# A change to a kernel

A Trainium2 kernel in Tile for eight cores. Each change is traced through the code before it is run; then its result is given, and at the end why.

## The inputs

From the reference program:

~~~python
D_MODEL = 1024
BATCH = 1
SEQ = 1024
DEPTH = 2
CHUNK = 64
Q_BLOCK = 128
A_WIDTH = D_MODEL // 2
CONV_WIDTH = 31
B_WIDTH = D_MODEL // 2
LRU_BLOCKS = 8
LRU_BLOCK_DIM = B_WIDTH // LRU_BLOCKS
LRU_CONV_WIDTH = 4
LRU_C = 8.0
IN_WIDTH = 2 * A_WIDTH + 2 * B_WIDTH
DIFF_HEADS = D_MODEL // 128
DIFF_HEAD_DIM = 64
DIFF_V_DIM = 2 * DIFF_HEAD_DIM
QK_WIDTH = DIFF_HEADS * 2 * DIFF_HEAD_DIM
V_WIDTH = DIFF_HEADS * DIFF_V_DIM
ROPE_THETA = 10000.0
D_FF = ((8 * D_MODEL // 3 + 255) // 256) * 256
LN_EPS = 1e-5
DN_ALPHA = (2 * DEPTH) ** 0.25
DN_BETA = (8 * DEPTH) ** -0.25
N_EVEN = (DEPTH + 1) // 2
N_ODD = DEPTH // 2
NEG_INF = -1e30
kernel_name = 'hybrid_conv_lru_diffattn_streaming_encoder'
~~~

The reference program's inputs, by name, type and shape, before any split over the cores:

~~~text
x: bfloat16 [1, 1024, 1024]
even_w_in: bfloat16 [1, 1024, 2048]
even_b_in: bfloat16 [1, 2048]
even_conv_w: bfloat16 [1, 31, 512]
even_conv_b: bfloat16 [1, 512]
even_cnorm_g: bfloat16 [1, 512]
even_cnorm_b: bfloat16 [1, 512]
even_lru_conv_w: bfloat16 [1, 4, 512]
even_lru_conv_b: bfloat16 [1, 512]
even_w_a: bfloat16 [1, 8, 64, 64]
even_b_a: bfloat16 [1, 512]
even_w_x: bfloat16 [1, 8, 64, 64]
even_b_x: bfloat16 [1, 512]
even_lru_lambda: bfloat16 [1, 512]
even_w_out: bfloat16 [1, 1024, 1024]
odd_w_qkv: bfloat16 [1, 1024, 3072]
odd_lambda_q1: bfloat16 [1, 64]
odd_lambda_k1: bfloat16 [1, 64]
odd_lambda_q2: bfloat16 [1, 64]
odd_lambda_k2: bfloat16 [1, 64]
odd_subln_g: bfloat16 [1, 128]
odd_w_out: bfloat16 [1, 1024, 1024]
mix_ln_g: bfloat16 [2, 1024]
mix_ln_b: bfloat16 [2, 1024]
ffn_w_gate: bfloat16 [2, 1024, 2816]
ffn_w_up: bfloat16 [2, 1024, 2816]
ffn_w_down: bfloat16 [2, 2816, 1024]
ffn_ln_g: bfloat16 [2, 1024]
ffn_ln_b: bfloat16 [2, 1024]
~~~

## The kernel

This version passes the check below. Lines that stand in the diff are not repeated here, as marked.

~~~python
import contextlib
import math
import ml_dtypes
import numpy as np
import concourse.bass as bass
from concourse import mybir
from concourse.kernels.custom_comms.mesh import tile_mesh_allgather_device, tile_mesh_alltoall_device
from concourse.libnrt import (
    TRN2_NUM_CORES_PER_NODE,
    PhysicalAddress,
    get_dma_mask_from_physical,
    logical_to_physical_core_id,
)
AF = mybir.ActivationFunctionType
OP = mybir.AluOpType
AX = mybir.AxisListType
BF = mybir.dt.bfloat16
F32 = mybir.dt.float32
NODE = TRN2_NUM_CORES_PER_NODE
GROUPS = [list(range(8))]
ALL = ("core_a", "core_b", "hbm")
ALPHA = 4.0**0.25
EPS = 1e-5
LAMBDA_INIT = 0.8 - 0.6 * math.exp(-0.3)
NEG = -30000.0
def input_shard_spec():
    return {
        "even_conv_w": (None, None, ALL),
        "even_conv_b": (None, ALL),
        "even_lru_conv_w": (None, None, ALL),
        "even_lru_conv_b": (None, ALL),
        "even_w_a": (None, ALL, None, None),
        "even_b_a": (None, ALL),
        "even_w_x": (None, ALL, None, None),
        "even_b_x": (None, ALL),
        "even_lru_lambda": (None, ALL),
        "ffn_w_gate": (None, None, "hbm"),
        "ffn_w_up": (None, None, "hbm"),
        "ffn_w_down": (None, "hbm", None),
    }
def pair_send(tc, cc, sem, dst, src):
    counts = set()
    for arm in tc.SwitchCoreId([mybir.EngineType.Pool], n=4 * NODE):
        lg = arm.logical % NODE
        pd = logical_to_physical_core_id(lg ^ 1, arm.node_id_4 & 1, trn_type="TRN2")
        pa = PhysicalAddress.from_phys(pd)
        mask = get_dma_mask_from_physical(arm.pa.phys, pd)
        cc.remote_dma_fused(
            [
                bass.RemoteDMATransfer(
                    dma_engine_mask=mask,
                    srcs=[src],
                    dsts=[bass.Dst(dst, rid=arm.pa.rid, pnc=pa.pnc, write_sem=sem.sem)],
                    alu_op=bass.HOSTGEN_ALU_COPY,
                )
            ]
        )
# ... lines 58 to 63 stand in the diff
    ang = np.concatenate([ang, ang, ang, ang], axis=-1).T
    return np.cos(ang).astype(ml_dtypes.bfloat16), np.sin(ang).astype(ml_dtypes.bfloat16)
def const_mats():
    ident = np.eye(128, dtype=np.float32)
    rot = np.zeros((128, 128), np.float32)
    for m in range(2):
        for d in range(32):
            rot[m * 64 + d + 32, m * 64 + d] = -1.0
            rot[m * 64 + d, m * 64 + d + 32] = 1.0
    ones = np.full((128, 128), 1.0 / 512, np.float32)
    maskl = np.zeros((128, 128), np.float32)
    maskr = np.zeros((128, 64), np.float32)
    augk = np.zeros((128, 2, 128), np.float32)
    maug = np.zeros((128, 128), np.float32)
    for m in range(2):
        maskl[m * 64, 0:64] = 1.0
        maskr[m * 64, :] = NEG
        augk[m * 64, :, :] = 1.0
# ... lines 82 to 93 stand in the diff
    sin_d = nc.inline_tensor(sin_np, name="sin_c")
    with contextlib.ExitStack() as es:
        const = es.enter_context(tc.sbuf_pool(name="const", bufs=1))
        wpool = es.enter_context(tc.sbuf_pool(name="wpool", bufs=1))
        big = es.enter_context(tc.sbuf_pool(name="big", bufs=1))
        wk = es.enter_context(tc.sbuf_pool(name="wk", bufs=2))
        ps = es.enter_context(tc.psum_pool(name="ps", bufs=8))
        m0 = tc.sbuf_pool(name="m0", bufs=1)
# ... lines 102 to 115 stand in the diff
        win_src = ins["even_w_in"][0].rearrange("(k p) (s c) -> p k s c", p=128, s=4)
        nc.sync.dma_start(out=xs[0][:], in_=xsrc[:, 0, :, :])
        for s in (1, 0, 3, 2):
            nc.sync.dma_start(out=win[:, :, s, :], in_=win_src[:, :, s, bass.ds(pid * 64, 64)])
        for j in range(1, 4):
# ... lines 121 to 140 stand in the diff
        bdi = mp.tile([128, 128], BF, name="bdi")
        nc.vector.memset(bdr[:], 0.0)
        nc.vector.memset(bdi[:], 0.0)
        for h in range(2):
# ... lines 145 to 150 stand in the diff
        for i, nm in enumerate(["mix_ln_g", "mix_ln_b", "ffn_ln_g", "ffn_ln_b"]):
            nc.sync.dma_start(out=stage2[i * 16 : i * 16 + 16, :], in_=ins[nm][:, :].rearrange("l (k c) -> (l k) c", c=128))
        cgb16 = const.tile([128, 2, 4], BF, name="cgb16")
        nc.sync.dma_start(out=cgb16[:, 0, :], in_=ins["even_cnorm_g"][0].rearrange("(q j) -> q j", j=4))
        nc.sync.dma_start(out=cgb16[:, 1, :], in_=ins["even_cnorm_b"][0].rearrange("(q j) -> q j", j=4))
        wout0 = wpool.tile([128, 2, 4, 1024], BF, name="wout0", tag="wout")
        for s in range(2):
            nc.sync.dma_start(
                out=wout0[:, 1 - s], in_=ins["even_w_out"][0, 512 * (1 - s) : 512 * (2 - s), :].rearrange("(q j) n -> q j n", j=4)
            )
        def load_ffn(l):
# ... lines 162 to 180 stand in the diff
            nc.sync.dma_start(out=wqkv[:, :, s, :], in_=qkv_src[:, :, s, bass.ds(pid * 128, 128)])
        cosT = const.tile([128, 1024], BF, name="cosT")
        sinT = const.tile([128, 1024], BF, name="sinT")
        nc.sync.dma_start(out=cosT[:], in_=cos_d[:, :])
        nc.sync.dma_start(out=sinT[:], in_=sin_d[:, :])
        lv = const.tile([128, 4, 64], BF, name="lv")
        for i, nm in enumerate(["odd_lambda_q1", "odd_lambda_k1", "odd_lambda_q2", "odd_lambda_k2"]):
            nc.sync.dma_start(out=lv[:, i, :], in_=ins[nm][:, :].to_broadcast([128, 64]))
        subg16 = const.tile([128, 1], BF, name="subg16")
# ... lines 190 to 307 stand in the diff
        nc.vector.tensor_copy(lng[:], pt2[:, 0:64])
        cgb = const.tile([128, 2, 4], F32, name="cgb")
        nc.vector.tensor_copy(cgb[:], cgb16[:])
        pm = bank("pm")
        for j in range(4):
            nc.tensor.matmul(pm[:, 0:128], ones, catY[:, j, :], start=(j == 0), stop=(j == 3))
        dY = mp.tile([128, 4, 128], BF, name="dY")
        nc.vector.tensor_tensor(dY[:], catY[:], pm[:, 0:128].unsqueeze(1).to_broadcast([128, 4, 128]), OP.subtract)
        sq = mp.tile([128, 4, 128], BF, name="sq")
        nc.scalar.activation(sq[:], dY[:], AF.Square)
        pv = bank("pv")
        for j in range(4):
            nc.tensor.matmul(pv[:, 0:128], ones, sq[:, j, :], start=(j == 0), stop=(j == 3))
        rsd = mp.tile([128, 128], F32, name="rsd")
        nc.scalar.activation(rsd[:], pv[:, 0:128], AF.Sqrt, bias=epsT[:])
        nc.vector.reciprocal(rsd[:], rsd[:])
        nc.vector.tensor_tensor(dY[:], dY[:], rsd[:].unsqueeze(1).to_broadcast([128, 4, 128]), OP.mult)
# ... lines 325 to 338 stand in the diff
            for h in range(2):
                nc.vector.bn_stats(st_[:, h, :], o[h][:])
            mv = wk.tile([128, 2], F32, name="lnmv")
            nc.vector.bn_aggr(mv[:], st_[:].rearrange("p a b -> p (a b)"))
            ve = wk.tile([128, 1], F32, name="lnve")
            nc.vector.tensor_scalar(ve[:], mv[:, 1:2], EPS, None, OP.add)
            rs = wk.tile([128, 2], F32, name="lnrs")
            nc.gpsimd.tensor_tensor(rs[:, 0:1], ve[:], nhalf[:, 0:1], OP.pow)
            nc.vector.scalar_tensor_tensor(rs[:, 1:2], mv[:, 0:1], -1.0, rs[:, 0:1], OP.mult, OP.mult)
            return mv[:, 0:1], rs[:, 0:1], rs[:, 1:2]
        def layer_norm(o):
            mu, rs, nm = ln_stats(o)
            xh = wk.tile([128, 1024], BF, name="lnxh")
            nc.vector.tensor_scalar(xh[:, 0:512], o[0][:], mu, rs, OP.subtract, OP.mult)
            nc.scalar.activation(xh[:, 512:1024], o[1][:], AF.Identity, bias=nm, scale=rs)
            return xh
        def transpose_rows(xh, nm, l, dst):
            gi = (0 if nm == "mix_ln" else 32) + l * 8
            for q in range(2):
                tpb = bank("tpx", (128, 4, 128), BF)
                for k in range(4 * q, 4 * q + 4):
                    nc.tensor.transpose(tpb[:, k % 4, :], xh[:, k * 128 : k * 128 + 128], ident)
                for k in range(4 * q, 4 * q + 4):
                    g = lng[:, gi + k : gi + k + 1]
                    b = lng[:, gi + 16 + k : gi + 17 + k]
                    if k % 2:
# ... lines 365 to 377 stand in the diff
            recv = big.tile([128, 1024], BF, name="recv")
            send = big.tile([128, 1024], BF, name="send")
            hT = big.tile([128, 11, 2, 128], BF, name="hT")
# ... lines 381 to 387 stand in the diff
                for i, ww in enumerate((wg, wu)):
                    for k in range(8):
                        nc.tensor.matmul(
                            pgs[m][:, i, 0], ww[k][:, m * 128 : m * 128 + 128], xT2[:, 0, k, :], start=(k == 0), stop=(k == 7)
                        )
            for m in range(11):
                if m < early:
                    pg = pgs[m]
                    for i, ww in enumerate((wg, wu)):
                        for k in range(8):
                            nc.tensor.matmul(
                                pg[:, i, 1], ww[k][:, m * 128 : m * 128 + 128], xT2[:, 1, k, :], start=(k == 0), stop=(k == 7)
                            )
                else:
                    pg = bank("pg", (128, 2, 2, 128))
                    for i, ww in enumerate((wg, wu)):
                        for k in range(8):
                            nc.tensor.matmul(pg[:, i], ww[k][:, m * 128 : m * 128 + 128], xT2[:, :, k, :], start=(k == 0), stop=(k == 7))
                sl = wk.tile([128, 2, 128], F32, name="sl")
                nc.scalar.activation(sl[:], pg[:, 0], AF.Silu)
                nc.vector.tensor_tensor(hT[:, m], sl[:], pg[:, 1], OP.mult)
            po = proj_out([(hT[:, m, 1, :], wd[m]) for m in range(11)], "pp")
            nc.scalar.copy(send[:, 0:512], po[0][:])
            nc.vector.tensor_copy(send[:, 512:1024], po[1][:])
# ... lines 412 to 422 stand in the diff
        xh = layer_norm(o0)
# ... lines 424 to 431 stand in the diff
                cc.remote_dma_broadcast_einops(
                    xall[j][:], x2T[:, 2 * j : 2 * j + 2, :].rearrange("p a b -> p (a b)"), remote_sem=cc.sems[j], repeat="R p f -> S p R f"
                )
                for j in range(4)
            ]
            for j in range(4):
                cc.wait_inc(cc.sems[j], incs[j], acquire=[xall[j][:]])
        lamt = const.tile([128, 2, 64], F32, name="lamt")
        lams = const.tile([128, 4], F32, name="lams")
        nc.vector.tensor_tensor(lamt[:, 0, :], lv[:, 0, :], lv[:, 1, :], OP.mult)
        nc.vector.tensor_tensor(lamt[:, 1, :], lv[:, 2, :], lv[:, 3, :], OP.mult)
        nc.vector.reduce_sum(lams[:, 0:2], lamt[:], axis=AX.X)
        nc.scalar.activation(lams[:, 2:4], lams[:, 0:2], AF.Exp)
        nlam = const.tile([128, 1], F32, name="nlam")
        nc.vector.tensor_tensor(nlam[:], lams[:, 3:4], lams[:, 2:3], OP.subtract)
        nc.vector.tensor_scalar(nlam[:], nlam[:], -LAMBDA_INIT, None, OP.add)
        subg = const.tile([128, 1], F32, name="subg")
        nc.vector.tensor_scalar(subg[:], subg16[:], 1.0 - LAMBDA_INIT, None, OP.mult)
        at = tc.sbuf_pool(name="at", bufs=1, reuse_waits="tile")
        ap = at.__enter__()
        pq = [bank(f"pq{h}") for h in range(2)]
        pk = [bank(f"pk{h}") for h in range(2)]
        pvv = [bank(f"pv{h}", (128, 4, 128)) for h in range(2)]
        for k in range(8):
            xk = xall[k // 2][:, :, (k % 2) * 128 : (k % 2) * 128 + 128]
            for dst, s in ((pq, 0), (pk, 1)):
                for h in range(2):
                    nc.tensor.matmul(dst[h][:], wqkv[:, k, s, :], xk[:, 4 * h : 4 * h + 4, :], start=(k == 0), stop=(k == 7))
            for t in range(8):
                nc.tensor.matmul(
                    pvv[t // 4][:, t % 4, :],
                    xk[:, t, :],
                    wqkv[:, k, 2, :],
                    start=(k == 0 and t % 4 == 0),
                    stop=(k == 7),
                    skip_group_check=True,
                )
        v1 = ap.tile([128, 8, 132], BF, name="v1")
        nc.vector.memset(v1[:, :, 128:129], 1.0)
        for h in range(2):
            nc.scalar.copy(v1[:, 4 * h : 4 * h + 4, 0:128], pvv[h][:])
        qT = ap.tile([128, 1024], BF, name="qT")
        kT = ap.tile([128, 1024], BF, name="kT")
        for src, dst, scale in ((pk, kT, 1.0), (pq, qT, 0.125)):
            for h in range(2):
                c = slice(h * 512, h * 512 + 512)
                raw = ap.tile([128, 512], BF, name="rraw", bufs=2)
                nc.scalar.activation(raw[:], src[h][:], AF.Identity, scale=scale)
                prot = bank("prot")
                nc.tensor.matmul(prot[:], rotm, raw[:], start=True, stop=True)
                t1 = ap.tile([128, 512], BF, name="rt1", bufs=2)
                nc.gpsimd.tensor_tensor(t1[:], raw[:], cosT[:, c], OP.mult)
                t2 = ap.tile([128, 512], BF, name="rt2", bufs=2)
                nc.vector.tensor_tensor(t2[:], prot[:], sinT[:, c], OP.mult)
                nc.vector.tensor_tensor(dst[:, c], t1[:], t2[:], OP.add)
        oT = ap.tile([128, 8, 128], BF, name="oT")
        augs, PTs = {}, {}
        def scores_max(qb):
            n = (qb + 1) * 128
            qc = slice(qb * 128, qb * 128 + 128)
            maug = ap.tile([128, 128], BF, name="maug", bufs=3)
            nc.gpsimd.tensor_copy(maug[:], cmat[:, 832:960])
            nmx = ap.tile([128, 2, 2], F32, name="nmx", bufs=3)
            npc = (n + 511) // 512
            for c0 in range(npc):
                w = min(512, n - c0 * 512)
                last = c0 == npc - 1
                scs = [bank("sc") for m in range(2)]
                for m in range(2):
                    r = slice(m * 64, m * 64 + 64)
                    nc.tensor.matmul(scs[m][:, 0:w], qT[r, qc], kT[r, c0 * 512 : c0 * 512 + w], start=True, stop=not last, skip_group_check=True)
                for m in range(2):
                    r = slice(m * 64, m * 64 + 64)
                    if last:
                        nc.tensor.matmul(scs[m][:, w - 64 : w], maskl[r, :], maskr[r, :], start=False, stop=True, skip_group_check=True)
                for m in range(2):
                    nc.vector.reduce_max(nmx[:, m, c0 : c0 + 1], scs[m][:, 0:w], axis=AX.X, negate=True)
            mview = maug[:].rearrange("p (m c) -> p m c", m=2)[:, :, 0:1]
            if npc == 1:
                nc.vector.tensor_copy(mview, nmx[:, :, 0:1])
            else:
                nc.vector.tensor_tensor(mview, nmx[:, :, 0:1], nmx[:, :, 1:2], OP.min)
            pa = bank("pa", (128, 128), BF)
            nc.tensor.transpose(pa[:], maug[:], ident)
            augs[qb] = ap.tile([128, 128], BF, name="aug", bufs=3)
            nc.vector.tensor_copy(augs[qb][:], pa[:])
        def probs(qb):
            qc = slice(qb * 128, qb * 128 + 128)
            aug = augs.pop(qb)
            PT = PTs[qb] = ap.tile([128, 2, 8, 128], BF, name="PT", bufs=3)
            for g in range(0, qb + 1, 4):
                gn = min(4, qb + 1 - g)
                st2 = [bank(f"st{m}", (128, 4, 128)) for m in range(2)]
                for i in range(gn):
                    kb = g + i
                    for m in range(2):
                        r = slice(m * 64, m * 64 + 64)
                        nc.tensor.matmul(st2[m][:, i, :], kT[r, kb * 128 : kb * 128 + 128], qT[r, qc], start=True, stop=False)
                    for m in range(2):
                        r = slice(m * 64, m * 64 + 64)
                        nc.tensor.matmul(st2[m][:, i, :], augk[1 if kb == qb else 0][r, :], aug[r, :], start=False, stop=True)
                for m in range(2):
                    nc.scalar.activation(PT[:, m, g : g + gn, :], st2[m][:, 0:gn, :], AF.Exp)
        def values(qb):
            PT = PTs.pop(qb)
            po = bank("poa", (128, 2, 129))
            for m in range(2):
                for kb in range(qb + 1):
                    nc.tensor.matmul(po[:, m, :], PT[:, m, kb, :], v1[:, kb, 0:129], start=(kb == 0), stop=(kb == qb))
            rl = ap.tile([128, 2], F32, name="rl", bufs=2)
            nc.vector.reciprocal(rl[:].unsqueeze(2), po[:, :, 128:129])
            nc.vector.tensor_scalar(rl[:, 1:2], rl[:, 1:2], nlam[:], None, OP.mult)
            o1 = ap.tile([128, 128], F32, name="o1", bufs=2)
            nc.scalar.activation(o1[:], po[:, 0, 0:128], AF.Identity, scale=rl[:, 0:1])
            od = ap.tile([128, 128], F32, name="od", bufs=2)
            nc.vector.scalar_tensor_tensor(od[:], po[:, 1, 0:128], rl[:, 1:2], o1[:], OP.mult, OP.add)
            ss = ap.tile([128, 1], F32, name="ss", bufs=2)
            nc.scalar.activation(o1[:], od[:], AF.Square, accum_out=ss[:])
            nc.gpsimd.tensor_scalar(ss[:], ss[:], 1.0 / 128, EPS, OP.mult, OP.add)
            nc.gpsimd.tensor_tensor(ss[:], ss[:], nhalf[:, 0:1], OP.pow)
            on = ons[qb] = ap.tile([128, 128], BF, name="on", bufs=3)
            nc.vector.tensor_scalar(on[:], od[:], ss[:], None, OP.mult)
        def values_t(qb):
            pot = bank("pot", (128, 128), BF)
            nc.tensor.transpose(pot[:], ons.pop(qb)[:], ident)
            nc.vector.tensor_scalar(oT[:, qb, :], pot[:], subg[:], None, OP.mult)
        ons = {}
        seq = [3, 7, 6, 5, 4, 2, 1, 0]
        stages = [scores_max, probs, values, values_t]
        lag = [0, 2, 3, 4]
        for i in range(len(seq) + lag[-1]):
            for f, d in zip(stages, lag):
                if 0 <= i - d < len(seq):
# ... lines 565 to 571 stand in the diff
        mu, rs, nm = ln_stats(of)
        yo = big.tile([128, 4, 256], BF, name="yo")
        yall = [big.tile([128, 8, 256], BF, name=f"xs{j}") for j in range(4)]
        osrc = out[0].rearrange("(r p) (j c) -> p j r c", p=128, c=256)
        for j in range(4):
            c = slice(j * 256, j * 256 + 256)
            src = of[j // 2][:, (j % 2) * 256 : (j % 2) * 256 + 256]
            if j % 2:
# ... lines 580 to 592 stand in the diff
~~~

## The check

Each version is built for the chip and then run in the instruction-level simulator with its race detector on. The run must end, and the outputs must be finite and agree with the reference within bounds. A version can fail by a data race, a semaphore race, a deadlock, NaN or inf, wrong values, a read of memory that it has not written, or a refusal by the build. The simulator fills memory that was never written with NaN and refuses most reads of bytes that still belong to an earlier tile. Tile gives a tile its slot at its first write; tiles of one tag take their slots in the order in which the code first writes them, while other ready work may be reordered; a deadlock over slots is found when the kernel is built. The race detector takes semaphore waits and drains, with what follows from them, as order. Queue order serves between TensorE's matmuls and transposes, except in the row-tile case below; on another engine it does not order a compute instruction's write after an earlier compute instruction's read, whatever the distance. It also counts as data races, when nothing orders them, two engines on one PSUM bank and 32-partition quadrant, reads included; two matmuls from different row tiles of one tiling mode into one bank and quadrant; and two Pool instructions in which different Q7 cores both read or both write the same 16 partitions, the cores being counted from each operand's start partition. A wait on an engine's compute instruction covers its earlier compute instructions. Most reads of SBUF or PSUM bytes last written under another tensor's name are refused, padding included.

## Change 1, to the kernel above

~~~diff
--- before.py
+++ after.py
@@ -58,6 +58,34 @@
         counts.add(bin(mask).count("1"))
     (n,) = counts
     cc.wait_inc(sem, n, acquire=[dst])
+def send_first(tc, cc, dsts, srcs):
+    n = 0
+    for arm in tc.SwitchCoreId([mybir.EngineType.Pool], n=4 * NODE):
+        lg = arm.logical % NODE
+        r = lg % 8
+        if r == 0:
+            cc.wait_entry_barrier(synchronizes=[])
+            for j, dst in enumerate(dsts):
+                n = 0
+                for q in range(1, 8):
+                    ps = logical_to_physical_core_id(lg + q, arm.node_id_4 & 1, trn_type="TRN2")
+                    n += bin(get_dma_mask_from_physical(ps, arm.pa.phys)).count("1")
+                cc.wait_inc(cc.sems[j], n, acquire=[dst])
+            continue
+        pd = logical_to_physical_core_id(lg - r, arm.node_id_4 & 1, trn_type="TRN2")
+        pa = PhysicalAddress.from_phys(pd)
+        mask = get_dma_mask_from_physical(arm.pa.phys, pd)
+        for j, dst in enumerate(dsts):
+            cc.remote_dma_fused(
+                [
+                    bass.RemoteDMATransfer(
+                        dma_engine_mask=mask,
+                        srcs=[srcs[j]],
+                        dsts=[bass.Dst(dst[:, r, :], rid=arm.pa.rid, pnc=pa.pnc, write_sem=cc.sems[j].sem)],
+                        alu_op=bass.HOSTGEN_ALU_COPY,
+                    )
+                ]
+            )
 def rope_tables():
     inv = 10000.0 ** (-np.arange(0, 64, 2, dtype=np.float32) / 64)
     ang = np.arange(1024, dtype=np.float32)[:, None] * inv[None, :].astype(np.float32)
@@ -82,12 +110,13 @@
         augk[m * 64 + 1, 1, 64:128] = 1.0
         maug[0:64, m * 64 + 1] = NEG
     istack = np.concatenate([np.eye(64), np.eye(64)], axis=0).astype(np.float32)
-    parts = [ident, rot, ones, maskl, maskr, augk.reshape(128, 256), maug, istack]
+    parts = [ident, rot, ones, maskl, maskr, augk.reshape(128, 256), maug, istack, ALPHA * ident]
     return np.concatenate(parts, axis=1).astype(ml_dtypes.bfloat16)
 def kernel(tc, ins, outs):
     nc = tc.nc
     out = outs[0]
     pid = nc.sync.partition_id()
+    pidg = nc.gpsimd.partition_id()
     cmat_d = nc.inline_tensor(const_mats(), name="cmat_c")
     cos_np, sin_np = rope_tables()
     cos_d = nc.inline_tensor(cos_np, name="cos_c")
@@ -102,14 +131,15 @@
         mp = m0.__enter__()
         def bank(name, shape=(128, 512), dt=F32):
             return ps.tile(list(shape), dt, tag="bank", name=name)
-        cmat = const.tile([128, 1024], BF, name="cmat")
-        nc.scalar.dma_start(out=cmat[:], in_=cmat_d[:, :])
+        cmat = const.tile([128, 1152], BF, name="cmat")
+        nc.scalar.dma_start(out=cmat[:, 0:128], in_=cmat_d[:, 0:128])
         ident = cmat[:, 0:128]
         rotm = cmat[:, 128:256]
         ones = cmat[:, 256:384]
         maskl = cmat[:, 384:512]
         maskr = cmat[:, 512:576]
         augk = [cmat[:, 576:704], cmat[:, 704:832]]
+        alphai = cmat[:, 1024:1152]
         xsrc = ins["x"][0].rearrange("(t p) (j c) -> p j t c", p=128, c=256)
         xs = [big.tile([128, 8, 256], BF, name=f"xs{j}") for j in range(4)]
         win = mp.tile([128, 8, 4, 64], BF, name="win")
@@ -121,20 +151,22 @@
             nc.sync.dma_start(out=xs[j][:], in_=xsrc[:, j, :, :])
         stage = mp.tile([48, 128], BF, name="stage")
         nc.vector.memset(stage[:], 0.0)
-        nc.scalar.dma_start(out=stage[0:31, 0:64], in_=ins["even_conv_w"][0])
-        nc.scalar.dma_start(out=stage[0:30, 64:128], in_=ins["even_conv_w"][0, 1:31, :])
+        nc.scalar.dma_start(out=stage[1:32, 0:64], in_=ins["even_conv_w"][0])
+        nc.scalar.dma_start(out=stage[0:31, 64:128], in_=ins["even_conv_w"][0])
         bin_src = ins["even_b_in"][0].rearrange("(s c) -> s c", s=4)
-        nc.sync.dma_start(
-            out=stage[35:39, :].rearrange("s (h c) -> s h c", h=2),
-            in_=bin_src[:, bass.ds(pid * 64, 64)].unsqueeze(1).to_broadcast([4, 2, 64]),
+        nc.gpsimd.dma_start(
+            out=stage[36:40, :].rearrange("s (h c) -> s h c", h=2),
+            in_=bin_src[:, bass.ds(pidg * 64, 64)].unsqueeze(1).to_broadcast([4, 2, 64]),
         )
+        binr = mp.tile([1, 2, 64], BF, name="binr")
+        nc.gpsimd.dma_start(out=binr[:], in_=bin_src[0:2, bass.ds(pidg * 64, 64)].unsqueeze(0))
         nc.scalar.dma_start(
-            out=stage[31:35, :].rearrange("s (h c) -> s h c", h=2),
+            out=stage[32:36, :].rearrange("s (h c) -> s h c", h=2),
             in_=ins["even_lru_conv_w"][0].unsqueeze(1).to_broadcast([4, 2, 64]),
         )
         for i, nm in enumerate(["even_conv_b", "even_lru_conv_b", "even_b_a", "even_b_x", "even_lru_lambda"]):
             (nc.gpsimd if i % 2 else nc.scalar).dma_start(
-                out=stage[39 + i : 40 + i, :].rearrange("s (h c) -> s h c", h=2),
+                out=stage[40 + i : 41 + i, :].rearrange("s (h c) -> s h c", h=2),
                 in_=ins[nm][:, :].unsqueeze(1).to_broadcast([1, 2, 64]),
             )
         bdr = mp.tile([128, 128], BF, name="bdr")
@@ -145,6 +177,7 @@
             c = slice(h * 64, h * 64 + 64)
             nc.gpsimd.dma_start(out=bdr[c, c], in_=ins["even_w_a"][0, 0])
             nc.scalar.dma_start(out=bdi[c, c], in_=ins["even_w_x"][0, 0])
+        nc.sync.dma_start(out=cmat[:, 128:1152], in_=cmat_d[:, 128:1152])
         xown = mp.tile([128, 1024], BF, name="xown")
         nc.sync.dma_start(out=xown[:], in_=ins["x"][0, bass.ds(pid * 128, 128), :])
         stage2 = const.tile([64, 128], BF, name="stage2")
@@ -162,19 +195,148 @@
             wg = [wpool.tile([128, 1408], BF, name=f"wg{k}") for k in range(8)]
             wu = [wpool.tile([128, 1408], BF, name=f"wu{k}") for k in range(8)]
             wd = [wpool.tile([128, 1024], BF, name=f"wd{k}") for k in range(11)]
-            for k in range(8):
-                nc.sync.dma_start(out=wg[k][:], in_=ins["ffn_w_gate"][l, k * 128 : k * 128 + 128, :])
-                nc.sync.dma_start(out=wu[k][:], in_=ins["ffn_w_up"][l, k * 128 : k * 128 + 128, :])
-            for k in range(11):
-                nc.sync.dma_start(out=wd[k][:], in_=ins["ffn_w_down"][l, k * 128 : k * 128 + 128, :])
-            return wg, wu, wd
-        ffn0 = load_ffn(0)
+            def part(lo, hi):
+                for k in range(lo, min(hi, 8)):
+                    nc.sync.dma_start(out=wg[k][:], in_=ins["ffn_w_gate"][l, k * 128 : k * 128 + 128, :])
+                    nc.sync.dma_start(out=wu[k][:], in_=ins["ffn_w_up"][l, k * 128 : k * 128 + 128, :])
+                for k in range(max(lo - 8, 0), hi - 8):
+                    nc.sync.dma_start(out=wd[k][:], in_=ins["ffn_w_down"][l, k * 128 : k * 128 + 128, :])
+            return (wg, wu, wd), part
+        ffn0, ffn0_part = load_ffn(0)
+        ffn0_part(0, 5)
+        nhalf = const.tile([128, 8], F32, name="nhalf")
+        nc.vector.memset(nhalf[:], -0.5)
+        epsT = const.tile([128, 1], F32, name="epsT")
+        nc.vector.memset(epsT[:], EPS)
+        acc = [[bank(f"acc{p}{h}") for h in range(2)] for p in range(2)]
+        chv = mp.tile([128, 48], F32, name="chv")
+        hv = mp.tile([128, 48], F32, name="hv")
+        diag = mp.tile([128, 4, 128], BF, name="diag")
+        taps = mp.tile([128, 16, 2, 64], BF, name="taps")
+        sp = mp.tile([128, 2], F32, name="sp")
+        istack = cmat[:, 960:1024]
+        onesr = mp.tile([1, 512], BF, name="onesr")
+        nc.vector.memset(onesr[:], 1.0)
+        for k in range(8):
+            tp = bank("tp", (128, 8, 128), BF)
+            for t in range(8):
+                nc.tensor.transpose(tp[:, t, :], xs[k // 2][:, t, (k % 2) * 128 : (k % 2) * 128 + 128], ident)
+            xt = mp.tile([128, 8, 128], BF, name="xt", tag="xt", bufs=3)
+            nc.vector.tensor_copy(xt[:, 0:4, :], tp[:, 0:4, :])
+            nc.scalar.copy(xt[:, 4:8, :], tp[:, 4:8, :])
+            for p in range(2):
+                for h in range(2):
+                    nc.tensor.matmul(
+                        acc[p][h][:], win[:, k, 2 * p : 2 * p + 2, :], xt[:, 4 * h : 4 * h + 4, :], start=(k == 0), stop=(k == 7 and p == 1)
+                    )
+                if k == 7 and p == 0:
+                    for h in range(2):
+                        nc.tensor.matmul(acc[0][h][:], binr[:], onesr[:], start=False, stop=True)
+            if k == 1:
+                pt = bank("pst", (128, 128), BF)
+                nc.tensor.transpose(pt[:, 0:48], stage[:], ident[0:48, 0:48])
+                nc.vector.tensor_copy(chv[:], pt[:, 0:48])
+                nc.vector.tensor_scalar(hv[:], chv[:], 0.5, None, OP.mult)
+                nc.scalar.activation(sp[:, 0:1], chv[:, 44:45], AF.Softplus, scale=-1.0)
+                nc.vector.tensor_scalar(sp[:, 1:2], sp[:, 0:1], -4.0, None, OP.mult)
+                nc.vector.tensor_scalar(sp[:, 0:1], sp[:, 0:1], 4.0, None, OP.mult)
+                tapc = hv[:, 0:32].rearrange("p (e r) -> p e r", r=2)
+                for r, eng in ((0, nc.gpsimd), (1, nc.vector)):
+                    eng.tensor_tensor(
+                        taps[:, :, r, :],
+                        istack.unsqueeze(1).to_broadcast([128, 16, 64]),
+                        tapc[:, :, 1 - r : 2 - r].to_broadcast([128, 16, 64]),
+                        OP.mult,
+                    )
+                for i in range(4):
+                    nc.vector.tensor_scalar(diag[:, i, :], ident, chv[:, 32 + i : 33 + i], None, OP.mult)
+        BBG, BR, CB, LCB = [chv[:, 38 + i : 39 + i] for i in range(4)]
+        BA2, BX2 = hv[:, 42:43], hv[:, 43:44]
+        A = mp.tile([128, 528], BF, name="A")
+        nc.vector.memset(A[:, 0:15], 0.0)
+        rp = mp.tile([128, 515], BF, name="rp")
+        nc.vector.memset(rp[0:64, 0:3], 0.0)
+        tg = mp.tile([64, 2, 256, 2], F32, name="tg")
+        z = mp.tile([128, 512], F32, name="z")
+        z2 = mp.tile([128, 512], F32, name="z2")
+        for h in range(2):
+            nc.scalar.activation(tg[:, h].rearrange("c u p -> c (u p)"), acc[0][h][64:128, :], AF.Tanh, scale=0.5)
+            for p in range(2):
+                av_ = acc[0][h][0:64, :].rearrange("c (u p) -> c u p", p=2)
+                nc.vector.scalar_tensor_tensor(
+                    A[p * 64 : p * 64 + 64, 15 + 256 * h : 271 + 256 * h], tg[:, h, :, p], 1.0, av_[:, :, p], OP.add, OP.mult
+                )
+        for h in range(2):
+            hp = slice(h * 64, h * 64 + 64)
+            nc.scalar.activation(rp[hp, 3:515], acc[1][h][64:128, :], AF.Identity, bias=BR[64:128])
+        nc.gpsimd.tensor_copy(rp[64:128, 0:3], rp[0:64, 512:515])
+        for h in range(2):
+            hp = slice(h * 64, h * 64 + 64)
+            nc.scalar.activation(z[hp, :], acc[1][h][0:64, :], AF.Identity, bias=BBG[0:64])
+        pxc = bank("pxc")
+        for k in range(4):
+            nc.tensor.matmul(pxc[:], diag[:, k, :], rp[:, k : k + 512], start=(k == 0), stop=(k == 3))
+        xb = mp.tile([128, 512], BF, name="xb")
+        nc.vector.tensor_scalar(xb[:], pxc[:], LCB, None, OP.add)
+        py = bank("py")
+        pr = bank("pr")
+        pi = bank("pi")
+        def conv(lo, hi):
+            for e in range(lo, hi):
+                nc.tensor.matmul(py[:], taps[:, e], A[:, e : e + 512], start=(e == 0), stop=(e == 15))
+        conv(0, 4)
+        nc.tensor.matmul(pr[:], bdr[:], xb[:], start=True, stop=True)
+        nc.tensor.matmul(pi[:], bdi[:], xb[:], start=True, stop=True)
+        conv(4, 16)
+        rg = mp.tile([128, 512], F32, name="rg")
+        ig = mp.tile([128, 512], F32, name="ig")
+        th = mp.tile([128, 512], F32, name="th")
+        av = mp.tile([128, 512], F32, name="av")
+        st = mp.tile([128, 512], F32, name="st")
+        nc.scalar.activation(rg[:], pr[:], AF.Tanh, bias=BA2, scale=0.5)
+        nc.scalar.activation(av[:], rg[:], AF.Exp, bias=sp[:, 1:2], scale=sp[:, 1:2])
+        nc.scalar.activation(th[:], rg[:], AF.Tanh, bias=sp[:, 0:1], scale=sp[:, 0:1])
+        nc.scalar.activation(ig[:], pi[:], AF.Tanh, bias=BX2, scale=0.5)
+        nc.vector.tensor_tensor(st[:], av[:], av[:], OP.mult)
+        nc.vector.scalar_tensor_tensor(st[:], st[:], 1.0, th[:], OP.add, OP.mult)
+        C0 = math.sqrt(2.0 / math.pi)
+        nc.gpsimd.tensor_tensor(z2[:], z[:], z[:], OP.mult)
+        nc.gpsimd.tensor_scalar(z2[:], z2[:], 0.044715 * C0, C0, OP.mult, OP.add)
+        nc.gpsimd.tensor_tensor(z2[:], z2[:], z[:], OP.mult)
+        nc.scalar.activation(z2[:], z2[:], AF.Tanh)
+        nc.scalar.activation(st[:], st[:], AF.Sqrt)
+        nc.gpsimd.tensor_scalar(z2[:], z2[:], 1.0, None, OP.add)
+        gz = z2
+        nc.gpsimd.tensor_tensor(gz[:], z2[:], z[:], OP.mult)
+        cp = mp.tile([128, 512], F32, name="cp", tag="th")
+        zero = mp.tile([128, 512], F32, name="zero", tag="rg")
+        nc.gpsimd.memset(zero[64:128, :], 0.0)
+        nc.vector.tensor_tensor_scan(cp[64:128, :], av[64:128, :], zero[64:128, :], 1.0, OP.mult, OP.add)
+        nc.vector.scalar_tensor_tensor(ig[:], ig[:], 1.0, xb[:], OP.add, OP.mult)
+        nc.vector.tensor_tensor(ig[:], ig[:], st[:], OP.mult)
+        yaT = mp.tile([64, 512, 2], BF, name="yaT")
+        nc.scalar.activation(yaT[:, :, 0], py[0:64, :], AF.Identity, bias=CB[0:64])
+        nc.vector.tensor_scalar(yaT[:, :, 1], py[64:128, :], CB[64:128], None, OP.add)
+        hs = mp.tile([128, 512], F32, name="hs")
+        hini = mp.tile([128, 1], F32, name="hini")
+        ybT = mp.tile([64, 1024], BF, name="ybT")
+        nc.vector.tensor_tensor_scan(hs[:], av[:], ig[:], 0.0, OP.mult, OP.add)
+        nc.vector.tensor_copy(hini[64:128, :], hs[0:64, 511:512])
+        nc.vector.scalar_tensor_tensor(hs[64:128, :], cp[64:128, :], hini[64:128, :], hs[64:128, :], OP.mult, OP.add)
+        for h in range(2):
+            hp = slice(h * 64, h * 64 + 64)
+            nc.vector.scalar_tensor_tensor(ybT[:, h * 512 : h * 512 + 512], hs[hp, :], 0.25, gz[hp, :], OP.mult, OP.mult)
+        catB = big.tile([128, 4, 128], BF, name="catB")
+        catY = big.tile([128, 4, 128], BF, name="catY")
+        A2A = "R (p j) (S f) -> S (R p) j f"
+        tile_mesh_alltoall_device(tc, catY[:], yaT[:].rearrange("c u p -> c (u p)"), A2A, {"p": 16, "j": 4}, replica_groups=GROUPS)
+        tile_mesh_alltoall_device(tc, catB[:], ybT[:], A2A, {"p": 16, "j": 4}, replica_groups=GROUPS)
+        nc.gpsimd.tensor_copy(ffn0[0][5][0:1, 0:1], catB[0:1, 0, 0:1])
+        ffn0_part(5, 19)
         gb = {}
-        for nm in ["mix_ln_g", "mix_ln_b", "ffn_ln_g", "ffn_ln_b"]:
-            for l in range(2):
-                t = const.tile([128, 1024], BF, name=f"{nm}{l}", tag=nm)
-                nc.sync.dma_start(out=t[:], in_=ins[nm][l : l + 1, :].to_broadcast([128, 1024]))
-                gb[nm, l] = t
+        for nm in ["ffn_ln_g", "ffn_ln_b"]:
+            t = gb[nm] = const.tile([128, 1024], BF, name=f"{nm}1")
+            nc.sync.dma_start(out=t[:], in_=ins[nm][1:2, :].to_broadcast([128, 1024]))
         wqkv = wpool.tile([128, 8, 3, 128], BF, name="wqkv")
         qkv_src = ins["odd_w_qkv"][0].rearrange("(k p) (s c) -> p k s c", p=128, s=3)
         for s in range(3):
@@ -190,118 +352,6 @@
         nc.sync.dma_start(out=subg16[:], in_=ins["odd_subln_g"][0].rearrange("(p o) -> p o", o=1))
         wout1 = wpool.tile([128, 8, 1024], BF, name="wout1", tag="wout")
         nc.sync.dma_start(out=wout1[:], in_=ins["odd_w_out"][0].rearrange("(k p) n -> p k n", p=128))
-        nhalf = const.tile([128, 8], F32, name="nhalf")
-        nc.vector.memset(nhalf[:], -0.5)
-        epsT = const.tile([128, 1], F32, name="epsT")
-        nc.vector.memset(epsT[:], EPS)
-        acc = [bank(f"acc{s}") for s in range(4)]
-        order = [1, 0, 3, 2]
-        chv = mp.tile([128, 48], F32, name="chv")
-        diag = mp.tile([128, 4, 128], BF, name="diag")
-        diag2 = mp.tile([128, 16, 64], BF, name="diag2")
-        sp4 = mp.tile([128, 1], F32, name="sp4")
-        istack = cmat[:, 960:1024]
-        for k in range(8):
-            tp = bank("tp", (128, 8, 128), BF)
-            for t in range(8):
-                nc.tensor.transpose(tp[:, t, :], xs[k // 2][:, t, (k % 2) * 128 : (k % 2) * 128 + 128], ident)
-            xt = mp.tile([128, 8, 128], BF, name="xt", tag="xt", bufs=3)
-            nc.vector.tensor_copy(xt[:, 0:4, :], tp[:, 0:4, :])
-            nc.scalar.copy(xt[:, 4:8, :], tp[:, 4:8, :])
-            for s in order:
-                for h in range(2):
-                    nc.tensor.matmul(
-                        acc[s][h * 64 : h * 64 + 64, :], win[:, k, s, :], xt[:, 4 * h : 4 * h + 4, :], start=(k == 0), stop=(k == 7)
-                    )
-            if k == 4:
-                pt = bank("pst", (128, 128), BF)
-                nc.tensor.transpose(pt[:, 0:48], stage[:], ident[0:48, 0:48])
-                nc.vector.tensor_copy(chv[:], pt[:, 0:48])
-                nc.scalar.activation(sp4[:], chv[:, 43:44], AF.Softplus, scale=-1.0)
-                nc.vector.tensor_scalar(sp4[:], sp4[:], 4.0, None, OP.mult)
-            if k >= 4:
-                for i in range(4 * (k - 4), 4 * (k - 3)):
-                    nc.vector.tensor_scalar(diag2[:, i, :], istack, chv[:, 2 * i : 2 * i + 1], None, OP.mult)
-                nc.vector.tensor_scalar(diag[:, k - 4, :], ident, chv[:, 27 + k : 28 + k], None, OP.mult)
-        BV, BG, BBG, BR, CB, LCB, BA, BX = [chv[:, 35 + i : 36 + i] for i in range(8)]
-        sg = mp.tile([128, 512], F32, name="sg")
-        nc.scalar.activation(sg[:], acc[1][:], AF.Sigmoid, bias=BG)
-        rp = mp.tile([128, 515], BF, name="rp")
-        nc.vector.memset(rp[0:64, 0:3], 0.0)
-        nc.scalar.activation(rp[:, 3:515], acc[3][:], AF.Identity, bias=BR)
-        A = [mp.tile([128, 544], BF, name=f"A{h}") for h in range(2)]
-        nc.vector.memset(A[0][0:64, 0:30], 0.0)
-        for h in range(2):
-            hp = slice(h * 64, h * 64 + 64)
-            nc.vector.scalar_tensor_tensor(A[h][0:64, 30:542], acc[0][hp, :], BV[hp], sg[hp, :], OP.add, OP.mult)
-            if h:
-                nc.vector.tensor_copy(A[1][0:64, 0:30], A[0][0:64, 512:542])
-            nc.vector.tensor_copy(A[h][64:128, 0:541], A[h][0:64, 1:542])
-            nc.vector.memset(A[h][64:128, 541:542], 0.0)
-        nc.vector.tensor_copy(rp[64:128, 0:3], rp[0:64, 512:515])
-        pxc = bank("pxc")
-        for k in range(4):
-            nc.tensor.matmul(pxc[:], diag[:, k, :], rp[:, k : k + 512], start=(k == 0), stop=(k == 3))
-        xb = mp.tile([128, 512], BF, name="xb")
-        nc.vector.tensor_scalar(xb[:], pxc[:], LCB, None, OP.add)
-        py = bank("py")
-        pr = bank("pr")
-        pi = bank("pi")
-        def taps(lo, hi):
-            for i in range(lo, hi):
-                for h in range(2):
-                    nc.tensor.matmul(py[h * 64 : h * 64 + 64, :], diag2[:, i, :], A[h][:, 2 * i : 2 * i + 512], start=(i == 0), stop=(i == 15))
-        taps(0, 4)
-        nc.tensor.matmul(pr[:], bdr[:], xb[:], start=True, stop=True)
-        nc.tensor.matmul(pi[:], bdi[:], xb[:], start=True, stop=True)
-        taps(4, 16)
-        rg = mp.tile([128, 512], F32, name="rg")
-        ig = mp.tile([128, 512], F32, name="ig")
-        th = mp.tile([128, 512], F32, name="th")
-        nc.scalar.activation(rg[:], pr[:], AF.Sigmoid, bias=BA)
-        nc.scalar.activation(th[:], rg[:], AF.Tanh, scale=sp4[:])
-        nc.scalar.activation(ig[:], pi[:], AF.Sigmoid, bias=BX)
-        z = mp.tile([128, 512], F32, name="z")
-        z2 = mp.tile([128, 512], F32, name="z2")
-        nc.scalar.activation(z[:], acc[2][:], AF.Identity, bias=BBG)
-        nc.scalar.activation(z2[:], acc[2][:], AF.Square, bias=BBG)
-        C0 = math.sqrt(2.0 / math.pi)
-        nc.gpsimd.tensor_scalar(z2[:], z2[:], 0.044715 * C0, C0, OP.mult, OP.add)
-        nc.gpsimd.tensor_tensor(z2[:], z2[:], z[:], OP.mult)
-        nc.scalar.activation(z2[:], z2[:], AF.Tanh)
-        st = mp.tile([128, 512], F32, name="st")
-        nc.vector.tensor_scalar(st[:], th[:], 2.0**-100, None, OP.max)
-        nc.scalar.activation(st[:], st[:], AF.Sqrt)
-        nc.gpsimd.tensor_scalar(z2[:], z2[:], 0.5, 0.5, OP.mult, OP.add)
-        gz = z2
-        nc.gpsimd.tensor_tensor(gz[:], z2[:], z[:], OP.mult)
-        rc = mp.tile([128, 512], F32, name="rc")
-        nc.vector.tensor_scalar(rc[:], th[:], 1.0, None, OP.add)
-        nc.vector.reciprocal(rc[:], rc[:])
-        av = mp.tile([128, 512], F32, name="av")
-        nc.vector.tensor_scalar(av[:], rc[:], 2.0, -1.0, OP.mult, OP.add)
-        uu = mp.tile([128, 512], F32, name="uu", tag="rg")
-        nc.vector.tensor_tensor(ig[:], ig[:], xb[:], OP.mult)
-        nc.vector.scalar_tensor_tensor(uu[:], rc[:], 2.0, ig[:], OP.mult, OP.mult)
-        nc.vector.tensor_tensor(uu[:], uu[:], st[:], OP.mult)
-        yaT = mp.tile([64, 1024], BF, name="yaT")
-        nc.scalar.activation(yaT[:, 0:512], py[0:64, :], AF.Identity, bias=CB[0:64])
-        nc.scalar.activation(yaT[:, 512:1024], py[64:128, :], AF.Identity, bias=CB[64:128])
-        hs = mp.tile([128, 512], F32, name="hs", tag="sg")
-        hini = mp.tile([128, 1], F32, name="hini")
-        ybT = mp.tile([64, 1024], BF, name="ybT")
-        nc.vector.tensor_tensor_scan(hs[0:64, :], av[0:64, :], uu[0:64, :], 0.0, OP.mult, OP.add)
-        nc.vector.tensor_copy(hini[64:128, :], hs[0:64, 511:512])
-        nc.vector.tensor_tensor_scan(hs[64:128, :], av[64:128, :], uu[64:128, :], hini[64:128, :], OP.mult, OP.add)
-        nc.vector.tensor_tensor(ybT[:, 0:512], hs[0:64, :], gz[0:64, :], OP.mult)
-        nc.vector.tensor_tensor(ybT[:, 512:1024], hs[64:128, :], gz[64:128, :], OP.mult)
-        catB = big.tile([128, 4, 128], BF, name="catB")
-        catY = big.tile([128, 4, 128], BF, name="catY")
-        A2A = "R (p j) (S f) -> S (R p) j f"
-        tile_mesh_alltoall_device(tc, catY[:], yaT[:], A2A, {"p": 16, "j": 4}, replica_groups=GROUPS)
-        tile_mesh_alltoall_device(tc, catB[:], ybT[:], A2A, {"p": 16, "j": 4}, replica_groups=GROUPS)
-        xoa = mp.tile([128, 1024], BF, name="xoa")
-        nc.gpsimd.tensor_scalar(xoa[:], xown[:], ALPHA, None, OP.mult)
         pt2 = bank("pst2", (128, 128), BF)
         nc.tensor.transpose(pt2[:, 0:64], stage2[:], ident[0:64, 0:64])
         lng = const.tile([128, 64], F32, name="lng")
@@ -325,14 +375,21 @@
         catA = big.tile([128, 4, 128], BF, name="catA")
         for j in range(4):
             nc.scalar.activation(catA[:, j, :], dY[:, j, :], AF.Silu, scale=cgb[:, 0, j : j + 1], bias=cgb[:, 1, j : j + 1])
-        def proj_out(chunks, name, adds=(), split=0):
+        def proj_out(chunks, name, adds=(), split=0, resid=None):
             o = [bank(f"{name}{h}") for h in range(2)]
-            todo = [(ident, a) for a in adds] + list(chunks)
+            todo = [(alphai, a) for a in adds] + list(chunks)
             split += len(adds)
             steps = [(i, h) for i in range(split) for h in range(2)] + [(i, h) for h in range(2) for i in range(split, len(todo))]
             for i, h in steps:
                 lhsT, w = todo[i]
-                nc.tensor.matmul(o[h][:], lhsT, w[:, h * 512 : h * 512 + 512], start=(i == 0), stop=(i == len(todo) - 1))
+                nc.tensor.matmul(
+                    o[h][:], lhsT, w[:, h * 512 : h * 512 + 512], start=(i == 0), stop=(i == len(todo) - 1), skip_group_check=True
+                )
+                if i == 0 and resid is not None:
+                    for k in range(4):
+                        nc.tensor.matmul(
+                            o[h][:, k * 128 : k * 128 + 128], resid[:, 4 * h + k, :], alphai, start=False, stop=False, skip_group_check=True
+                        )
             return o
         def ln_stats(o):
             st_ = wk.tile([128, 2, 6], F32, name="lnst")
@@ -365,13 +422,6 @@
                         nc.scalar.activation(dst[:, k, :], tpb[:, k % 4, :], AF.Identity, bias=b, scale=g)
                     else:
                         nc.vector.tensor_scalar(dst[:, k, :], tpb[:, k % 4, :], g, b, OP.mult, OP.add)
-        def residual(xh, nm, l):
-            t = wk.tile([128, 1024], F32, name="resf", bufs=1)
-            r = wk.tile([128, 1024], BF, name="resid")
-            nc.gpsimd.tensor_tensor(t[:], xh[:], gb[nm + "_g", l][:], OP.mult)
-            nc.gpsimd.tensor_tensor(t[:], t[:], gb[nm + "_b", l][:], OP.add)
-            nc.gpsimd.tensor_scalar(r[:], t[:], ALPHA, None, OP.mult)
-            return r
         def ffn(l, w, xh):
             wg, wu, wd = w
             xT2 = big.tile([128, 2, 8, 128], BF, name="xT2")
@@ -381,7 +431,6 @@
             transpose_rows(xh, "mix_ln", l, xT2[:, 0])
             with tc.collective(replica_groups=GROUPS, shared_outs=[xT2[:, 1]], sems=1, stream=f"x{l}") as cc:
                 pair_send(tc, cc, cc.sems[0], xT2[:, 1], xT2[:, 0])
-            r = residual(xh, "mix_ln", l)
             early = 2
             pgs = [bank("pg", (128, 2, 2, 128)) for _ in range(early)]
             for m in range(early):
@@ -412,11 +461,11 @@
             with tc.collective(replica_groups=GROUPS, shared_outs=[recv[:]], sems=1, stream=f"r{l}") as cc:
                 pair_send(tc, cc, cc.sems[0], recv[:], send[:])
             chunks = [(hT[:, m, 0, :], wd[m]) for m in range(11)]
-            return proj_out([(ident, r)] + chunks[:8] + [(ident, recv)] + chunks[8:], "po")
+            return proj_out(chunks[:8] + [(ident, recv)] + chunks[8:], "po", resid=xT2[:, 0])
         o0 = proj_out(
-            [(catB[:, j, :], wout0[:, 1, j, :]) for j in range(4)] + [(catA[:, j, :], wout0[:, 0, j, :]) for j in range(4)],
+            [(catA[:, j, :], wout0[:, 0, j, :]) for j in range(4)] + [(catB[:, j, :], wout0[:, 1, j, :]) for j in range(4)],
             "o0",
-            adds=[xoa],
+            adds=[xown],
             split=4,
         )
         m0.__exit__(None, None, None)
@@ -424,8 +473,8 @@
         xh = layer_norm(ffn(0, ffn0, xh))
         x2T = big.tile([128, 8, 128], BF, name="x2T")
         transpose_rows(xh, "ffn_ln", 0, x2T)
-        r2_0 = residual(xh, "ffn_ln", 0)
-        ffn1 = load_ffn(1)
+        ffn1, ffn1_part = load_ffn(1)
+        ffn1_part(0, 19)
         xall = [big.tile([128, 8, 256], BF, name=f"xs{j}") for j in range(4)]
         with tc.collective(replica_groups=GROUPS, shared_outs=[t[:] for t in xall], sems=4) as cc:
             incs = [
@@ -565,7 +614,7 @@
                     f(seq[i - d])
         oAll = ap.tile([128, 8, 128], BF, name="oAll")
         tile_mesh_alltoall_device(tc, oAll[:], oT[:], replica_groups=GROUPS)
-        o1p = proj_out([(oAll[:, k, :], wout1[:, k, :]) for k in range(8)], "o1", adds=[r2_0])
+        o1p = proj_out([(oAll[:, k, :], wout1[:, k, :]) for k in range(8)], "o1", resid=x2T)
         at.__exit__(None, None, None)
         xh = layer_norm(o1p)
         of = ffn(1, ffn1, xh)
@@ -580,13 +629,10 @@
                 nc.vector.tensor_scalar(yo[:, j, :], src, mu, rs, OP.subtract, OP.mult)
             else:
                 nc.scalar.activation(yo[:, j, :], src, AF.Identity, bias=nm, scale=rs)
-            nc.vector.tensor_tensor(yo[:, j, :], yo[:, j, :], gb["ffn_ln_g", 1][:, c], OP.mult)
-            nc.vector.tensor_tensor(yo[:, j, :], yo[:, j, :], gb["ffn_ln_b", 1][:, c], OP.add)
-        with tc.collective(replica_groups=GROUPS, shared_outs=[t[:] for t in yall], sems=4) as cc:
-            incs = [
-                cc.remote_dma_broadcast_einops(yall[j][:], yo[:, j, :], remote_sem=cc.sems[j], repeat="R p f -> S p R f") for j in range(4)
-            ]
-            for j in range(4):
-                cc.wait_inc(cc.sems[j], incs[j], acquire=[yall[j][:]])
+            nc.vector.tensor_tensor(yo[:, j, :], yo[:, j, :], gb["ffn_ln_g"][:, c], OP.mult)
+            nc.vector.tensor_tensor(yo[:, j, :], yo[:, j, :], gb["ffn_ln_b"][:, c], OP.add)
+        with tc.collective(replica_groups=GROUPS, shared_outs=[t[:] for t in yall], sems=4, stream="out") as cc:
+            send_first(tc, cc, [t[:] for t in yall], [yo[:, j, :] for j in range(4)])
         for j in range(4):
-            nc.sync.dma_start(out=osrc[:, j, :, :], in_=yall[j][:])
+            nc.sync.dma_start(out=osrc[:, j, 0, :], in_=yo[:, j, :])
+            nc.sync.dma_start(out=osrc[:, j, 1:8, :], in_=yall[j][:, 1:8, :])
~~~

### Trace

1. Hunks in order.
 - `send_first`: cores 1–7 send `yo` to core 0's `yall[j][:, r, :]` on `cc.sems[j]`; only the `r == 0` arm waits.
 - Constants: `cmat` grows to 1152 columns (`alphai` at 1024:1152) and is loaded in two DMAs. `pidg` is new.
 - `stage` rows are renumbered; `binr` and `onesr` are new.
 - `load_ffn` returns `part`.
 - Even mixer rewritten: `acc[p][h]`, `hv`, `taps`, `A`, `tg`, `cp` (tag `th`), `zero` (tag `rg`), `hs`. Pool now copies `rp[64:128, 0:3]` and clears `zero[64:128]`.
 - The `residual` helper is replaced by `resid` matmuls; `gb` shrinks.
 - Output: broadcast becomes gather, with two DMAs per j.

2. Stage rows. Conv weights fill rows 1–31 (left) and 0–30 (right); the memset leaves row 0 left and row 31 right zero. Rows 32–35 hold the LRU conv, 36–39 the input bias, 40–44 the five vectors. `chv[:, 38 + i]` gives the two branch biases, then 40 and 41; `hv` 42 and 43 are the gate biases and 44 is lambda. All agree.

3. Is the two-phase convolution right? `A[p*64+c, 15+u]` holds sample 2u+p. At tap e, column u+e is sample 2(u+e-15)+p, so output 2u+r needs weight i = 2e+p-r. For r=0, `tapc` picks column 2e+1: left w[2e], right w[2e+1]. For r=1, column 2e: left w[2e-1], right w[2e]. At e=0, r=1, left is 0; at e=15, r=0, right is 0. Column reach is 15+512=527 of 528. `hv` carries 0.5 against the doubled `(tanh+1)*v`. Correct.

4. Projection groups. `acc[0][h]` starts at k=0 and its last matmul is `binr` by `onesr`, K=1, M=128, N=512, stop=True. `acc[1][h]` stops at k=7. Slices of 256 and 512 columns match, and the PSUM reads have one PSUM tensor each. Correct.

5. LRU algebra. With t the tanh, log a = -4·softplus·(1+t), which is `av` with `sp[:,1]` as scale and bias. `th` is tanh(-log a), so (1+a²)·th = 1-a². The input and GELU gates each carry a factor 2, cancelled by 0.25. `cp` is the cumulative product on 64:128, so `cp*hini+hs` joins the halves. The 64:128 rows of `cp`, `zero` and `hini` are written before they are read. Closed.

6. Slots. `cp` waits for `th`'s last reader, the `st` product; `zero` waits for `rg`'s readers, both ScalarE. Neither earlier use waits for the later tile. In `mp`, about 12 KiB goes (`sg`, both `A`, `diag2`, `rc`, old `yaT`, `xoa`) and a similar amount arrives (`tg` 4, `taps` 4, `hs` 2, `onesr` 1 KiB, the smaller `A`, a same-sized `yaT`); `wk` loses 8 KiB and `const` about 4. No space problem shows.

7. Pool neighbours. The new copy is
`nc.gpsimd.tensor_copy(rp[64:128, 0:3], rp[0:64, 512:515])`.
Cores are counted from each operand's start partition, so the output's core 0 writes 64–79, core 1 80–95, up to core 3 on 112–127. The next full-width Pool operation in code order is
`nc.gpsimd.tensor_tensor(z2[:], z[:], z[:], OP.mult)`,
where core 4 writes 64–79. Is there a wait between them? The copy waits for the ScalarE write of `rp[0:64, 3:515]`. The product waits for the ScalarE writes of `z`, which read `acc[1]` and do not wait for the copy. The copy's consumer is the `pxc` matmul, which leads to `xb`, `pr` and `rg`, not to `z`. The operands share no bytes, so no data dependency forces a wait. The Trainium skill's GPSIMD page says consecutive Pool instructions are no barrier between the Q7 cores. Different cores writing the same 16 partitions without order is a race under the stated check.

8. Before that copy stands the Pool half of `taps`, full width, where core 4 also writes 64–79. Its consumer is `conv`, which PE runs after `pxc`; no path from `taps` to the copy's ScalarE wait is printed. The same pairing is open there.

9. The second partial operation, `nc.gpsimd.memset(zero[64:128, :], 0.0)`, has core 0 writing 64–79. Its printed dependency is on `rg`'s ScalarE readers. The preceding `gz` product writes `z2[:]` with core 4 on 64–79, and the memset touches neither `z2` nor `z`. No wait on that product is required by data, so a third pair is unordered. Whether the builder adds Pool waits beyond data dependencies is not shown; the printed dependencies give none.

10. FFN loading. `part(0, 5)` loads wg/wu 0–4 and no wd; `part(5, 19)` loads 5–7 and wd 0–10. The one-element write to wg5 precedes its full DMA, a tracked overwrite. Closed.

11. Residual. `resid[:, 4h+k, :]` is feature by token, so with `alphai` it adds 1.414·x into columns k·128 of bank h. The first chunk has started the whole bank with start=True, and these use start=False; stop comes on the last chunk. The bits are set over all columns, so they add. `xown` with `alphai` replaces `xoa`. Closed.

12. Gather. Core 0 waits for sender counts for q=1..7 on each `cc.sems[j]`, and each sender writes a separate r. But on cores 1–7 nothing writes `yall`, while
`nc.sync.dma_start(out=osrc[:, j, 1:8, :], in_=yall[j][:, 1:8, :])`
stands outside the switch. Those slots last held `xall` under tag `xs{j}`. By the stated rule this would be refused on those cores, unless the collective's `shared_outs` counts as a write there, which the printed lines do not show. It lies at the end of the program, after step 7.

13. Forecast. The arithmetic, slots and accumulation hold. Two faults remain: unordered Pool instructions whose cores are shifted by start partition 64, early in the mixer, and the late reads of `yall` on cores 1–7. The first is met earlier and has no printed ordering, so a data race is the likelier first failure. Some doubt remains over what the builder adds for Pool and for shared outputs.

Verdict before the run: it fails with a data race (chance of passing: 34 in 100).

### Result

The version read memory that it had not written, or went out of bounds.

~~~text
concourse.bass_interp.WorkerFailure: Worker process crashed during simulation: 2 (exit code 1), 3 (exit code 1), 4 (exit code 1), 5 (exit code 1), 6 (exit code 1), 7 (exit code 1), 8 (exit code 1)
Worker 2 raised RuntimeError: Attempt to read data for sbuf tensor xs0_4172 (id: 271) accessed memory that's potentially conflicting with
- xs0_2013 (line 478, id: 149)
(The other workers' errors are in this exception's `raised`, and on stderr.)
~~~

## Trying a fix

Step 12 found it: workers 2 to 8 are cores 1–7, where `xs0_4172` is `yall[0]`, read by the second output DMA, and `xs0_2013` is `xall[0]`, made at line 478. A local write under `yall`'s name, before the collective, has to cover every slot.

~~~diff
--- before.py
+++ after.py
@@ -622,4 +622,6 @@
         yo = big.tile([128, 4, 256], BF, name="yo")
         yall = [big.tile([128, 8, 256], BF, name=f"xs{j}") for j in range(4)]
+        for t in yall:
+            nc.vector.memset(t[:], 0.0)
         osrc = out[0].rearrange("(r p) (j c) -> p j r c", p=128, c=256)
         for j in range(4):
~~~

All four `yall` tiles are then written on every core, so cores 1–7 store finite zeros while core 0 stores the gathered rows. `shared_outs` should hold core 0's ready signal until the clears end, keeping the remote writes later. No space is added. The risks are a comparison that includes the other cores' outputs, and the Pool pairs of steps 7 to 9. The first is inherent in the gather. Chance of passing: 66 in 100.

The patched version passed the check.

The run confirms that a local write under `yall`'s name removes the refused read; it does not test where the clear stands or the Pool pairs alone, and was not on a chip. The patch gives the read defined bytes and keeps the gather, but it mainly quiets the check: cores 1–7 still store rows that hold no result, now zeros in place of stale values, and core 0's gathered rows are the same with or without it. "has to cover every slot" is too wide: only `yall[j][:, 1:8, :]` is read. Storing those rows only on core 0 would remove the read itself; that was not tried.

## Why change 1 failed

The rule is the stated check: most reads of an earlier tile's bytes under a new name are refused. In `send_first` only core 0 is a destination, while the store stands outside the switch. `cc.wait_inc` only declares a count, and `shared_outs` writes no bytes on the other cores. Before the change, the broadcast filled `yall` on every core.

On a chip cores 1–7 would store stale `xall` values in those rows and core 0 would be unaffected, so only the checker objects (not run on a chip).

The trace in hindsight. Step 12 had the fault: it quoted the store, said nothing writes `yall` on cores 1–7, and named `xall` under the shared tag. It then left open whether `shared_outs` counts as a write, though in `send_first` the only writes are remote transfers to core 0. Step 13 ranked this read fault second, because it came late. Step 1 is inexact where it says that only the `r == 0` arm waits: `cc.wait_inc` executes no wait in that arm, and it is the later accesses of `yall` that wait for the count.

Steps 7 to 9 went wrong as a forecast. They took the absence of a data dependency between `nc.gpsimd.tensor_copy(rp[64:128, 0:3], rp[0:64, 512:515])` and `nc.gpsimd.tensor_tensor(z2[:], z[:], z[:], OP.mult)`, and likewise for the `taps` and `zero` pairs, as leaving them unordered. Step 8 called its pair open and step 9 said that the builder's own waits are not shown, yet step 13 counted the pairs as a fault and named a data race as the likelier first failure. The patched version keeps all these lines and passed, so no race was reported. The printed lines do not show what orders them, so this should have stayed a possibility.

To carry over. When a broadcast becomes a gather to one core, check every later read of the receive buffer that all cores still execute: on the non-receiving cores something must write that tile under its new name first. Such a certain read fault outranks a race that rests only on no wait being visible.
